# A change to a kernel

A Trainium2 kernel in Tile. Each change is traced through the code before it is run; then its result is given, and at the end why.

## The inputs

From the reference program:

~~~python
D_MODEL = 1024
BATCH = 1
SEQ = 256
DEPTH = 2
N_MIXERS = 2
N_POOL_GROUPS = 4
POOL_GROUP = D_MODEL // N_POOL_GROUPS
POOL_WINDOWS = (2, 4, 8, 16)
N_HEADS = 16
QK_NOPE = 64
QK_ROPE = 32
V_HEAD = 64
Q_LORA = D_MODEL // 4
KV_LORA = D_MODEL // 8
ROPE_THETA = 10000.0
D_FF = 11 * D_MODEL // 4
Q_BLOCK = 128
EPS = 1e-6
N_MOD = 9
N_POOL_LAYERS = (DEPTH + 1) // 2
N_MLA_LAYERS = DEPTH // 2
ATTN_SCALE = (QK_NOPE + QK_ROPE) ** -0.5
kernel_name = "hybrid_pool_mla_macaron_encoder"
_drawn_inputs = setup_inputs
def setup_inputs(seed: int = 0) -> dict:
    key = jax.random.key(seed)
    ks = jax.random.split(key, 20)
    n = jax.random.normal
    f32 = jnp.float32
    return {
        "x": n(ks[0], (BATCH, SEQ, D_MODEL), f32),
        "c": n(ks[1], (BATCH, D_MODEL), f32),
        "ada_w": n(ks[2], (DEPTH, D_MODEL, N_MOD * D_MODEL), f32) * (0.5 * D_MODEL ** -0.5),
        "ada_b": n(ks[3], (DEPTH, N_MOD * D_MODEL), f32) * 0.01,
        "norm_g": 1.0 + 0.05 * n(ks[4], (DEPTH, 6, D_MODEL), f32),
        "ffn_w_in": n(ks[5], (DEPTH, 2, D_MODEL, 2 * D_FF), f32) * D_MODEL ** -0.5,
        "ffn_w_out": n(ks[6], (DEPTH, 2, D_FF, D_MODEL), f32) * D_FF ** -0.5,
        "pool_w": n(ks[7], (N_POOL_LAYERS, N_POOL_GROUPS, POOL_GROUP, POOL_GROUP), f32) * POOL_GROUP ** -0.5,
        "pool_b": n(ks[8], (N_POOL_LAYERS, N_POOL_GROUPS, POOL_GROUP), f32) * 0.01,
        "pool_scale": 1.0 + 0.05 * n(ks[9], (N_POOL_LAYERS, D_MODEL), f32),
        "mla_w_in": n(ks[10], (N_MLA_LAYERS, D_MODEL, Q_LORA + KV_LORA + QK_ROPE), f32) * D_MODEL ** -0.5,
        "mla_q_norm": 1.0 + 0.05 * n(ks[11], (N_MLA_LAYERS, Q_LORA), f32),
        "mla_kv_norm": 1.0 + 0.05 * n(ks[12], (N_MLA_LAYERS, KV_LORA), f32),
        "mla_w_uq": n(ks[13], (N_MLA_LAYERS, Q_LORA, N_HEADS, QK_NOPE + QK_ROPE), f32) * Q_LORA ** -0.5,
        "mla_w_uk": n(ks[14], (N_MLA_LAYERS, KV_LORA, N_HEADS, QK_NOPE), f32) * KV_LORA ** -0.5,
        "mla_w_uv": n(ks[15], (N_MLA_LAYERS, KV_LORA, N_HEADS, V_HEAD), f32) * KV_LORA ** -0.5,
        "mla_w_o": n(ks[16], (N_MLA_LAYERS, N_HEADS * V_HEAD, D_MODEL), f32) * (N_HEADS * V_HEAD) ** -0.5,
    }
def setup_inputs(seed=0):
    import zlib
    import numpy as np
    out = dict(_drawn_inputs(seed))
    spreads = {}
    factors = {'pool_b': 4.215, 'mla_q_norm': 5.6}
    for name, (base, spread) in spreads.items():
        noise = np.random.default_rng([zlib.crc32(name.encode()), seed]).standard_normal(out[name].shape)
        drawn = base * np.exp(spread * noise) if base else spread * noise
        out[name] = __import__('jax').numpy.asarray(drawn.astype(out[name].dtype))
    for name, factor in factors.items():
        out[name] = (out[name] * factor).astype(out[name].dtype)
    return out
~~~

## The kernel

This version passes the check below. Parts that the changes do not touch are left out, as marked.

~~~python
import math
from contextlib import ExitStack
import numpy as np
import concourse.bass as bass
import concourse.tile as tile
from concourse import mybir
from concourse.masks import make_identity
from concourse._compat import with_exitstack
F32 = mybir.dt.float32
F32R = mybir.dt.float32r
AF = mybir.ActivationFunctionType
ALU = mybir.AluOpType
AX = mybir.AxisListType
P = 128
D = 1024
S = 256
NT = S // P
KD = D // P
DFF = 2816
CW = 256
NCH = DFF // CW
# ... lines 22 to 56 left out
):
    nc = tc.nc
    PSUM = bass.MemoryType.PSUM
    cpool = ctx.enter_context(tc.tile_pool(name="const", bufs=1))
    hlp = ctx.enter_context(tc.tile_pool(name="hl", bufs=N_HL))
    rawp = ctx.enter_context(tc.tile_pool(name="raw", bufs=N_RAW))
    rowp = ctx.enter_context(tc.tile_pool(name="row", bufs=2))
    smallp = ctx.enter_context(tc.tile_pool(name="small", bufs=2))
    statp = ctx.enter_context(tc.tile_pool(name="stat", bufs=4))
    psum = ctx.enter_context(tc.tile_pool(name="psum", bufs=2, space=PSUM))
# ... lines 67 to 69 left out
        return rawp.tile([P, 2048], F32, tag="raw", name=name)
    def tr_tile(name):
        return psum.tile([P, 512], F32, tag="tr", name=name)
    def acc_tile(t, name):
        return [psum.tile([P, 512], F32, tag=f"acc{t}{hf}", name=f"{name}_{hf}", bufs=1) for hf in range(2)]
    def hT_tile(t, part, name):
        return rowp.tile([P, KD, P], F32R, tag=f"hT{part}{t}", name=name, bufs=1)
# ... lines 77 to 79 left out
    def mm3(ps, lh, ll, rh, rl, first, last):
        nc.tensor.matmul(ps, lhsT=lh, rhs=rh, start=first, stop=False)
        nc.tensor.matmul(ps, lhsT=lh, rhs=rl, start=False, stop=False)
        nc.tensor.matmul(ps, lhsT=ll, rhs=rh, start=False, stop=last)
    def warm(n, tag, bufs):
        scratch = psum.tile([P, 512], F32, tag=tag, name="warm", bufs=bufs)
# ... lines 86 to 90 left out
    c_col = cpool.tile([P, KD], F32, name="c_col")
    nc.sync.dma_start(c_col, c_in.rearrange("o (p k) -> p (o k)", k=KD))
# ... lines 93 to 104 left out
    sc = cpool.tile([P, KD], F32, name="sc")
# ... lines 106 to 133 left out
    class Bulk:
        def __init__(self):
# ... lines 136 to 140 left out
            self.after = []
        def add(self, key, load, high, low):
            self.tasks.append((key, load, high, low))
# ... lines 144 to 176 left out
        def low_part(self, key, a, b, last, *rest):
            i = self.index(key)
            self.tasks[i][3](a, b, *rest)
            if last:
                assert i == self.done
                self.done += 1
                self.advance()
# ... lines 184 to 191 left out
        def finish_pe(self, n=99):
            self.after += [f() for f in self.fin[:n]]
            self.fin = self.fin[n:]
        def finish(self, n=99):
            self.finish_pe(n)
            for f in self.after:
                f()
            self.after = []
    bulk = Bulk()
    def split_work(name, st, put, width=2048):
        def high(lo_=0, hi_=width):
            if lo_ == 0:
                st.append(hl_tile(f"{name}H"))
            nc.scalar.copy(st[1][:, lo_:hi_], st[0][:, lo_:hi_])
        put_done = []
        def low(lo_=0, hi_=width, engine=nc.vector):
            if not put_done:
                st.append(hl_tile(f"{name}L"))
            raw, h, lo = st
            engine.tensor_sub(lo[:, lo_:hi_], raw[:, lo_:hi_], h[:, lo_:hi_].bitcast(F32))
            if not put_done:
                put_done.append(put(h, lo))
        return high, low
    mods = {}
    held = {}
    def ada_vector(layer, m, finish, hold=None, prefetch=None):
        st = {}
        wv = ada_w[layer].rearrange("(p k) n -> p k n", k=KD)
        def load(q):
            def go():
                if q == 1 and prefetch is not None:
                    prefetch()
                raw = raw_tile(f"ada{layer}{m}{q}")
                nc.sync.dma_start(
                    raw.rearrange("p (k n) -> p k n", k=2), wv[:, 2 * q : 2 * q + 2, m * D : (m + 1) * D]
                )
                st[q] = raw
            return go
        def compute(q):
            def go(j0=0, j1=2, n0=0, n1=D):
                rv = st[q].rearrange("p (k n) -> p k n", k=2)
                if q == 0 and j0 == 0:
                    st["acc"] = rowp.tile([P, D], F32, tag="acc", name=f"aacc{layer}{m}", bufs=3)
                acc = st["acc"]
                for j in range(j0, j1):
                    ada_step(acc[:, n0:n1], rv[:, j, n0:n1], 2 * q + j)
                if q == 3 and j1 == 2:
                    if hold is None:
                        bulk.fin += finish.parts(acc) if hasattr(finish, "parts") else [lambda: finish(acc)]
                    else:
                        held[hold] = lambda *args: finish(acc, *args)
            return go
        return [(("ada", layer, m, q), load(q), None, compute(q)) for q in range(4)]
    def ada_half(layer, m, hf, accs, pieces=(1, 1)):
        st = {}
        wv = ada_w[layer].rearrange("(p k) n -> p k n", k=KD)
        c0 = m * D + hf * 512
        def load(q):
            def go():
                raw = raw_tile(f"adah{m}{hf}{q}")
                rv = raw.rearrange("p (k n) -> p k n", k=4)
                for k in range(0, 4, 4 // pieces[q]):
                    ks = slice(k, k + 4 // pieces[q])
# ... lines 255 to 257 left out
        def compute(q):
            def go():
                rv = st.pop(q).rearrange("p (k n) -> p k n", k=4)
                if m not in accs:
                    accs[m] = rowp.tile([P, D], F32, tag="acc", name=f"aacc{layer}{m}", bufs=3)
# ... lines 263 to 265 left out
                if q == 1:
                    bulk.fin.append(lambda: finish_cols(layer, m, range(hf * 4, hf * 4 + 4))(acc))
# ... lines 268 to 273 left out
            nc.vector.scalar_tensor_tensor(acc, w, sc[:, k : k + 1], acc, op0=ALU.mult, op1=ALU.add)
    def finish_cols(layer, m, js=range(KD)):
        def go(acc, ps=None):
            ps = tr_tile(f"ps_mod{layer}{m}") if ps is None else ps
            j0, n = js[0], len(js)
            for j in js:
                nc.tensor.matmul(
                    ps[:, j : j + 1],
                    lhsT=acc[:, (j - j0) * P : (j - j0 + 1) * P],
                    rhs=ones[:, 0:1],
                    start=True,
                    stop=True,
                )
            if (layer, m) not in mods:
                mods[layer, m] = cpool.tile([P, KD], F32, name=f"mod{layer}{m}")
            col = mods[layer, m][:, j0 : j0 + n]
            b = C_B + layer * 72 + m * KD + j0
            def after():
                nc.vector.tensor_add(col, ps[:, j0 : j0 + n], cols[:, b : b + n])
                if m % 3 == 1:
                    g = (layer * 6 + 2 * (m // 3)) * KD + j0
                    nc.vector.scalar_tensor_tensor(col, col, 1.0, cols[:, g : g + n], op0=ALU.add, op1=ALU.mult)
            return after
        return go
    def finish_turned(layer, m):
        def parts(acc):
            def part(hf):
                ps = tr_tile(f"ps_turn{layer}{m}{hf}")
                for j in range(4):
                    c0 = (hf * 4 + j) * P
                    nc.tensor.transpose(ps[:, j * P : (j + 1) * P], acc[:, c0 : c0 + P], ident)
                if hf == 0:
                    mods[layer, m] = cpool.tile([P, KD], F32, name=f"mod{layer}{m}")
                col = mods[layer, m]
                def after():
                    nc.vector.reduce_sum(col[:, hf * 4 : hf * 4 + 4], ps.rearrange("p (j q) -> p j q", j=4), axis=AX.X)
                    if hf == 1:
                        b = C_B + layer * 72 + m * KD
                        nc.vector.tensor_add(col, col, cols[:, b : b + KD])
                        if m % 3 == 1:
                            g = (layer * 6 + 2 * (m // 3)) * KD
                            nc.vector.scalar_tensor_tensor(
                                col, col, 1.0, cols[:, g : g + KD], op0=ALU.add, op1=ALU.mult
                            )
                return after
            return [lambda: part(0), lambda: part(1)]
        def finish(acc):
            raise AssertionError
        finish.parts = parts
        return finish
    def shift_scale(layer, sub, held_ones=()):
        pieces = []
        for m in (3 * sub, 3 * sub + 1):
            hold = m in held_ones
            pieces += ada_vector(layer, m, (finish_cols if hold else finish_turned)(layer, m), (layer, m) if hold else None)
        return pieces
    def reduce_held(layer, m, *bank):
        return held.pop((layer, m))(*bank)
    def gate(layer, sub, hold=None, in_parts=True):
        m = 3 * sub + 2
        rows = []
        def prefetch():
            for hf in range(2):
                for ap in (
                    ada_b[layer : layer + 1, m * D + hf * 512 : m * D + (hf + 1) * 512],
                    norm_g[layer, 2 * sub + 1 : 2 * sub + 2, hf * 512 : (hf + 1) * 512],
                ):
                    r = rowp.tile([P, 512], F32, tag="bc", name="bc", bufs=4)
                    nc.sync.dma_start(r, ap.to_broadcast([P, 512]))
                    rows.append(r)
        def half(acc, dst, hf, ps, halves=None, staged=None):
            sl = slice(hf * 512, (hf + 1) * 512)
            src = acc[:, hf * 512 : (hf + 1) * 512]
            if halves is None:
                nc.tensor.matmul(ps, lhsT=ones, rhs=src, start=True, stop=True)
            else:
                for i, part in enumerate(halves):
                    nc.tensor.matmul(ps, lhsT=ones_r, rhs=part, start=i == 0, stop=i == 1)
            if staged is not None:
                staged.append(lambda: nc.scalar.copy(dst[:, sl], ps))
            def after():
                nc.vector.tensor_add(dst[:, sl], ps if staged is None else dst[:, sl], rows[2 * hf])
                nc.vector.scalar_tensor_tensor(
                    dst[:, sl], dst[:, sl], 1.0, rows[2 * hf + 1], op0=ALU.add, op1=ALU.mult
                )
            return after
        def row_tile():
            mods[layer, m] = rowp.tile([P, D], F32, tag="G", name=f"G{layer}{sub}", bufs=1)
            return mods[layer, m]
        def finish(acc, banks, staged=None, turns=None):
            dst = row_tile()
            afters = [None, None]
            def sums(hf):
                afters[hf] = half(acc, dst, hf, banks[hf], staged=staged)
            if turns is None:
                sums(0)
                sums(1)
            else:
                turns += [lambda: sums(0), lambda: sums(1)]
            def after(halves):
                for hf in halves:
                    afters[hf]()
            return after
        def parts(acc):
            st = []
            def part(hf):
                if hf == 0:
                    st.append(row_tile())
                return half(acc, st[0], hf, tr_tile(f"ps_row{layer}{m}{hf}"), splits[hf])
            splits = [None, None]
            for hf in range(2) if in_parts else ():
                pair = [rowp.tile([P, 512], F32R, tag="hs", name=f"row{x}", bufs=4) for x in "HL"]
# ... lines 386 to 388 left out
        finish.parts = parts
        return ada_vector(layer, m, finish, hold, prefetch)
# ... lines 391 to 415 left out
    def post_add(t, y, norm, G, last=False):
        r, tmp, early = norm
        s2 = None if last else statp.tile([P, 2], F32, tag="ss", name="s2")
        for hf in range(2):
# ... lines 420 to 425 left out
            if last:
# ... lines 427 to 430 left out
    def post(t, y, weight, G, last=False):
        return post_add(t, y, post_norm(t, y, weight, G), G, last)
# ... lines 433 to 440 left out
    def turn_half(t, hf, xr, ps=None):
        ps = tr_tile(f"ps_h{t}{hf}") if ps is None else ps
# ... lines 443 to 446 left out
    def mod_half(t, hf, ps, hT, layer, sub, on_act, own=False):
# ... lines 448 to 476 left out
    def pre(t, xr, layer, sub, mid=nop, banks=(None, None)):
        hT = new_hT(t)
        h0, l0, _ = mod_half(t, 0, turn_half(t, 0, xr, banks[0]), hT, layer, sub, True)
        h1, l1, _ = mod_half(t, 1, turn_half(t, 1, xr, banks[1]), hT, layer, sub, False)
# ... lines 481 to 486 left out
    class FFN:
# ... lines 488 to 497 left out
        def task_in(self, c, q):
            st = []
            def load():
                raw = raw_tile(f"wi{c}{q}")
                self.load_in(raw, c, q)
                st.append(raw)
# ... lines 504 to 512 left out
        def task_out(self, c):
            wo = ffn_w_out[self.layer, self.fi].rearrange("(a p) d -> p a d", p=P)
            st = []
            def load():
                raw = raw_tile(f"wo{c}")
                nc.sync.dma_start(raw.rearrange("p (a d) -> p a d", a=2), wo[:, 2 * c : 2 * c + 2, :])
                st.append(raw)
# ... lines 520 to 522 left out
        def plan(self, ada, first_chunk=0, extra_out=None, last=NCH - 1):
            ada = list(ada)
            slots = list(range(max(2, first_chunk - 1), last))
            per = {c: len(ada) * (i + 1) // len(slots) - len(ada) * i // len(slots) for i, c in enumerate(slots)}
            seq = []
            take = lambda n: [ada.pop(0) for _ in range(min(n, len(ada)))]
            if extra_out is not None:
                seq += [self.task_out(extra_out)]
            for c in range(first_chunk, NCH):
                if c == 2:
                    seq += [self.task_out(1)]
                seq += [self.task_in(c, 0), self.task_in(c, 1)]
                n = per.get(c - 1, 0)
                seq += take(n // 2)
                if c > 0 and c != 2:
                    seq += [self.task_out(c - 1)]
                seq += take(n - n // 2)
            seq += take(len(ada)) + [self.task_out(NCH - 1)]
            for t in seq:
                bulk.add(*t)
# ... lines 543 to 550 left out
        def mm_in(self, ps, c, t, hT, ks):
            hh, hl = hT
            for k in ks:
                wh, wl = self.wi[c, k // 4]
                mm3(ps, hh[:, k, :], hl[:, k, :], wh[:, k % 4, :], wl[:, k % 4, :], k == 0, k == KD - 1)
# ... lines 556 to 561 left out
        def inn(self, c, t, hT, mid=nop):
            ps = psum.tile([P, 512], F32, tag="in", name=f"in{c}{t}")
            self.mm_in(ps, c, t, hT, range(4))
            mid()
            self.mm_in(ps, c, t, hT, range(4, KD))
# ... lines 567 to 576 left out
        def outt(self, c, t, mid=nop):
            if t not in self.acc:
                self.acc[t] = acc_tile(t, f"acc{t}")
            acc = self.acc[t]
            gh, gl = self.st.pop((c, t))
# ... lines 582 to 596 left out
        def head(self, hT0, chain1):
# ... lines 598 to 608 left out
            bulk.low_part(wo0, 0, 1024, False)
            next(c1)
            bulk.low_part(wo0, 1024, 2048, True)
# ... lines 612 to 627 left out
        def head_first(self, hT, h0, halves):
            pss = {}
            for c in range(3):
                if c > 0:
                    a = acc_tile(c - 1, f"first{c}")
                for t in range(NT):
                    pss[c, t] = psum.tile([P, 512], F32, tag="in", name=f"in0{t}") if c == 0 else a[t]
# ... lines 635 to 642 left out
            def rest(c, t):
                if c == 0:
                    hh, hl = hT[t]
                    wh, wl = self.wi[0, 1]
                    for lh, w in ((hh, wh), (hl, wh), (hh, wl)):
                        for k in range(4, KD):
                            nc.tensor.matmul(
                                pss[c, t], lhsT=lh[:, k, :], rhs=w[:, k % 4, :], start=False,
                                stop=lh is hh and w is wl and k == KD - 1,
                            )
                else:
                    self.mm_in(pss[c, t], c, t, hT[t], range(4, KD))
# ... lines 655 to 683 left out
        def unit(self, c, t, hT):
# ... lines 685 to 694 left out
            self.pend_out.append(self.pend_tr.pop(0))
            self.pend_tr.append((c, t))
            if len(self.pend_out) > 1:
                self.outt(*self.pend_out.pop(0))
            bulk.finish(min(summed, 1))
# ... lines 700 to 703 left out
        def tail(self, hT, post0, pre0, after, next_weights, nxt=None, between=nop, between2=(nop, nop), silu_done=nop):
# ... lines 705 to 708 left out
            while len(self.pend_out) > 1:
                self.outt(*self.pend_out.pop(0))
# ... lines 711 to 714 left out
            bulk.finish()
# ... lines 716 to 726 left out
            xr = after(s2)
# ... lines 728 to 738 left out
    def pool_task():
        st = []
        def load():
# ... lines 742 to 745 left out
            st.append(raw)
        def put(h, lo):
            pool_st["w"] = (h.rearrange("p (k n) -> p k n", k=KD), lo.rearrange("p (k n) -> p k n", k=KD))
# ... lines 749 to 756 left out
    def pool_map(t, hT):
# ... lines 758 to 761 left out
        for hf in range(2):
            ps = psum.tile([P, 512], F32, tag="in", name=f"z{t}{hf}")
# ... lines 764 to 771 left out
            copies.append((z[:, sl], ps))
        return copies
    def pool_bias(t):
        acc = acc_tile(t, f"accp{t}")
# ... lines 776 to 784 left out
    def pool_mix(acc, t, tt, groups=range(NG)):
# ... lines 786 to 793 left out
    def pool_scale_rows(t, acc, halves=(0, 1)):
# ... lines 795 to 801 left out
    mla = {}
    def mla_tasks():
        wv = mla_w_in.rearrange("(k p) n -> p k n", p=P)
        n_in = 4 * WIN_COLS
        def add(key, fill, width, put):
            st = []
            def load():
                raw = raw_tile(key)
                fill(raw)
                st.append(raw)
            bulk.add((key,), load, *split_work(key, st, put, width))
        for q in range(2):
            add(
# ... lines 815 to 819 left out
                lambda h, lo, q=q: mla.__setitem__(
# ... lines 821 to 830 left out
        add("mukv", fill_ukv, 2048, lambda h, lo: mla.__setitem__("ukv", (h, lo)))
        for q in range(2):
            add(
# ... lines 834 to 836 left out
                lambda h, lo, q=q: mla.__setitem__(("uq", q), (h, lo)),
            )
        wov = mla_w_o.rearrange("(j p) d -> p j d", p=P)
        for q in range(4):
            add(
# ... lines 842 to 846 left out
                lambda h, lo, q=q: mla.__setitem__(
# ... lines 848 to 850 left out
    def mla_consts():
        mla["ktab"] = cpool.tile([P, NT, 64], F32, name="ktabs")
        nc.sync.dma_start(mla["ktab"], ktab)
    def mla_query_consts():
        mla["qtab"] = [smallp.tile([P, S], F32, tag="sil", name=f"qtab{a}") for a in range(2)]
        for a in range(2):
            nc.sync.dma_start(mla["qtab"][a], qtab[:, a, :])
    def mla_latents(t, hT, mid=nop, low_last=False):
        hh, hl = hT
        ps = psum.tile([P, 512], F32, tag="in", name=f"lat{t}")
        for half in range(2):
            if half == 1:
                mid()
            wh, wl = mla["win", half]
# ... lines 865 to 882 left out
    def mla_latents_norm(t, ps, ss):
# ... lines 884 to 887 left out
        cn = rowp.tile([P, 512], F32, tag="hs", name=f"cn{t}", bufs=4)
        kr = statp.tile([P, 64], F32, tag="kr", name="kr", bufs=2)
        nc.vector.tensor_mul(kr, ps[:, QL + KVL : WIN_COLS], mla["ktab"][:, t, :])
        def scale():
            nc.vector.tensor_scalar(cn[:, :QL], ps[:, :QL], r[:, 0:1], None, op0=ALU.mult)
            nc.scalar.activation(cn[:, QL : QL + KVL], ps[:, QL : QL + KVL], AF.Copy, scale=r[:, 1:2])
            nc.vector.tensor_add(
                cn[:, QL + KVL : 512].rearrange("p (r n) -> p r n", r=4),
                kr[:, 0:32].unsqueeze(1).to_broadcast([P, 4, 32]),
                kr[:, 32:64].unsqueeze(1).to_broadcast([P, 4, 32]),
            )
        return cn, scale
    def mla_latT(t, cn):
        if t == 0:
            lats = [rowp.tile([P, D], F32R, tag="acc", name=f"latT{i}", bufs=3) for i in range(2)]
            mla["latT"] = lats
        lq, lk = mla["latT"]
        ts = slice(t * P, (t + 1) * P)
        cqh = lq[:, 0:512].rearrange("p (k q) -> p k q", k=2)
        cql = lq[:, 512:1024].rearrange("p (k q) -> p k q", k=2)
        ckh, ckl = lk[:, 0:256], lk[:, 256:512]
        krh, krl = lk[:, 512:768], lk[:, 768:1024]
        pt = tr_tile(f"ps_lat{t}")
        for j in (0, 1, 2, 3):
            nc.tensor.transpose(pt[:, j * P : (j + 1) * P], cn[:, j * P : (j + 1) * P], ident)
        cs = rowp.tile([P, 512], F32, tag="hs", name=f"cs{t}", bufs=4)
        nc.vector.tensor_mul(
            cs[:, : 3 * P].rearrange("p (j q) -> p j q", j=3),
            pt[:, : 3 * P].rearrange("p (j q) -> p j q", j=3),
            cols[:, C_Q : C_Q + 3].unsqueeze(2).to_broadcast([P, 3, P]),
        )
        split(ckh[:, ts], ckl[:, ts], cs[:, 2 * P : 3 * P])
        split(krh[:, ts], krl[:, ts], pt[:, 3 * P :])
        split(cqh[:, :, ts], cql[:, :, ts], cs[:, : 2 * P].rearrange("p (k q) -> p k q", k=2))
        mla.update(cq=(cqh, cql), ck=(ckh, ckl), kr=(krh, krl))
    def mla_values(t):
        ckh, ckl = mla["ck"]
        uh, ul = mla["ukv"]
        ts = slice(t * P, (t + 1) * P)
        v = rowp.tile([P, D], F32, tag=f"hTH{t}", name=f"v{t}", bufs=1)
        mla["v", t] = v
        copies = []
        pss = acc_tile(1, f"v{t}")
        for hf in range(2):
            sl = slice(hf * 512, (hf + 1) * 512)
            wsl = slice(1024 + hf * 512, 1024 + (hf + 1) * 512)
            ps = pss[hf]
            mm3(ps, ckh[:, ts], ckl[:, ts], uh[:, wsl], ul[:, wsl], True, True)
            put = nc.scalar.copy if hf == 0 else nc.vector.tensor_copy
            copies.append(lambda put=put, sl=sl, ps=ps: put(v[:, sl], ps))
        return copies
# ... lines 939 to 945 stand in the diff
        kt = [
            rowp.tile([P, KD, P], F32R, tag=f"hTL{s}", name=f"kT{s}", bufs=1)
            .rearrange("p j q -> p (j q)")
            .rearrange("p (h x n) -> p h x n", h=2, x=2)
            for s in range(2)
        ]
        def rotary_keys(s):
            for x, kr_x in enumerate(mla["kr"]):
                nc.vector.tensor_copy(kt[s][64:128, 0, x, :], kr_x[64:128, :].bitcast(F32))
                nc.scalar.copy(kt[s][0:64, 1, x, :], kr_x[0:64, :].bitcast(F32))
        oTh = hl_tile("oTH").rearrange("p (j q) -> p j q", j=KD)
        oTl = hl_tile("oTL").rearrange("p (j q) -> p j q", j=KD)
        mla["o"] = (oTh, oTl)
        accs = {}
        st = {}
        LATE = HEADS - 3
        def att(i, h):
            if i not in accs:
                accs[i] = acc_tile(i, f"att{i}")
            return accs[i][h % 2]
        def pe_k(h):
            pr = h // 2
            ps = tr_tile(f"ps_k{pr}")
            wsl = slice(pr * P, (pr + 1) * P)
            mm3(ps[:, :S], uh[:, wsl], ul[:, wsl], ckh, ckl, True, True)
            st["k", pr] = ps
        def k_high(h):
            pr, s = h // 2, (h // 2) % 2
            for o in range(2):
                b = slice(o * 64, o * 64 + 64)
                nc.scalar.copy(kt[s][b, o, 0, :], st["k", pr][b, :S])
        def k_low(h):
            pr, s = h // 2, (h // 2) % 2
            ps = st.pop(("k", pr))
            for o in range(2):
                b = slice(o * 64, o * 64 + 64)
                nc.vector.tensor_sub(kt[s][b, o, 1, :], ps[b, :S], kt[s][b, o, 0, :].bitcast(F32))
        def pe_q(h):
            ps = tr_tile(f"ps_q{h}")
            wsl = slice(h * P, (h + 1) * P)
            for k in range(2):
                wh, wl = mla["uq", k]
                mm3(ps[:, :S], wh[:, wsl], wl[:, wsl], cqh[:, k, :], cql[:, k, :], k == 0, k == 1)
            st["q", h] = ps
        def q_mod(h):
            qm = smallp.tile([P, S], F32, tag="g", name=f"qm{h}")
            nc.vector.tensor_mul(qm, st["q", h][:, :S], mla["qtab"][h % 2])
            st["q", h] = qm
        def q_high(h):
            qh = smallp.tile([P, S], F32R, tag="gH", name=f"qh{h}", bufs=3)
            nc.scalar.copy(qh, st["q", h])
            st["qh", h] = qh
        def q_low(h):
            ql = smallp.tile([P, S], F32R, tag="gL", name=f"ql{h}", bufs=3)
            nc.vector.tensor_sub(ql, st["q", h], st["qh", h].bitcast(F32))
            st["q", h] = (st.pop(("qh", h)), ql)
        def pe_s(h):
            s = (h // 2) % 2
            qh, ql = st.pop(("q", h))
            ps = psum.tile([P, 512], F32, tag="in", name=f"s{h}")
# ... lines 1006 to 1016 left out
        def s_exp(h):
            ps, nm = st.pop(("s", h)), st.pop(("nm", h))
# ... lines 1019 to 1022 left out
                    p[:, t * S : (t + 1) * S], ps[:, t * S : (t + 1) * S], AF.Exp, bias=nm[:, t : t + 1],
                    accum_out=sm[:, t : t + 1],
                )
            st["p", h] = (p, sm)
        def p_norm(h):
            p, sm = st["p", h]
            rs = statp.tile([P, 2], F32, tag="rs", name=f"rs{h}")
            nc.vector.reciprocal(rs, sm)
            nc.gpsimd.tensor_scalar(p[:, 0:S], p[:, 0:S], rs[:, 0:1], None, op0=ALU.mult)
            nc.vector.tensor_scalar(p[:, S : 2 * S], p[:, S : 2 * S], rs[:, 1:2], None, op0=ALU.mult)
            st["p", h] = p
        def pe_pt(h):
            p = st.pop(("p", h))
            ps = att(0, h) if h < LATE else tr_tile(f"pt{h}")
            pv = ps.rearrange("p (k q) -> p k q", k=2)
            for kk in range(2):
                for t in range(NT):
                    nc.tensor.transpose(
                        pv[:, kk, t * P : (t + 1) * P], p[:, t * S + kk * P : t * S + (kk + 1) * P], ident
                    )
            st["pt", h] = ps
        def pt_copy(h):
            if h % 2 == 0:
                st["pT", h // 2] = rowp.tile([P, 2, 2, S], F32, tag="xr", name=f"pT{h // 2}")
            nc.scalar.copy(st["pT", h // 2][:, h % 2], st.pop(("pt", h)).rearrange("p (k q) -> p k q", k=2))
        def pe_pv(h):
            pr = h // 2
            pT = st.pop(("pT", pr))
            ps = (att(1, pr) if h < LATE + 1 else psum.tile([P, 512], F32, tag="in", name=f"pv{h}"))[:, 0:S]
            for kk in range(2):
                for o in range(2):
                    nc.tensor.matmul(
                        ps[o * 64 : o * 64 + 64, :],
                        lhsT=mla["v", kk][:, pr * P + o * 64 : pr * P + o * 64 + 64],
                        rhs=pT[:, o, kk, :],
                        start=kk == 0,
                        stop=kk == 1,
                    )
            st["o", pr] = ps
        def o_high(h):
            nc.scalar.copy(oTh[:, h // 2, :], st["o", h // 2])
        def o_low(h):
            nc.vector.tensor_sub(oTl[:, h // 2, :], st.pop(("o", h // 2)), oTh[:, h // 2, :].bitcast(F32))
        def on(i, lag, f):
            if 0 <= i - lag < HEADS:
                f(i - lag)
        even = lambda f: (lambda h: f(h) if h % 2 == 0 else None)
        odd = lambda f: (lambda h: f(h) if h % 2 == 1 else None)
        rotary_keys(0)
        for i in range(HEADS + 7):
            on(i, 5, pt_copy)
            on(i, 6, odd(o_high))
# ... lines 1075 to 1080 stand in the diff
            on(i, 0, even(k_high))
            on(i, 0, q_mod)
            on(i, 4, pe_pt)
            if i == 0:
                rotary_keys(1)
            during_act(i)
            on(i, 5, odd(pe_pv))
            on(i, 2, s_exp)
            on(i, 6, odd(o_low))
            during(i)
            on(i, 0, q_high)
            on(i, 0, even(k_low))
    def mla_out(t, acc, js):
        oTh, oTl = mla["o"]
        ts = slice(t * P, (t + 1) * P)
        for j in js:
            wh, wl = mla["wo", j // 2]
            for lhs, rhs, f, l in (
                (oTh, wh, j == 0, False),
                (oTh, wl, False, False),
                (oTl, wh, False, j == KD - 1),
            ):
                for hf in range(2):
                    nc.tensor.matmul(
                        acc[hf],
                        lhsT=lhs[:, j, ts],
                        rhs=rhs[:, j % 2, hf * 512 : (hf + 1) * 512],
                        start=f,
                        stop=l,
                    )
    f0, f2, f3, f5 = FFN(0, 0), FFN(0, 1), FFN(1, 0), FFN(1, 1)
    accs = {}
    first = ada_half(0, 0, 0, accs) + ada_half(0, 1, 0, accs, (1, 2))
    with_load = lambda t, f: (t[0], lambda: (t[1](), f()), *t[2:])
    first[1] = with_load(first[1], lambda: load_x(0))
    first[2] = with_load(first[2], lambda: load_x(1))
    h01, h11 = ada_half(0, 0, 1, accs), ada_half(0, 1, 1, accs, (1, 2))
    first += [f0.task_in_whole(0, 0), h01[0], f0.task_in(1, 0), h01[1], *h11, f0.task_in_whole(2, 0)]
    ss1 = shift_scale(0, 1)
    first += [f0.task_in(0, 1), ss1[0], f0.task_in(1, 1), ss1[1], f0.task_in(2, 1), f0.task_out(0)]
    first += [ss1[2], f0.task_out(1), ss1[3], f0.task_in(3, 0), f0.task_in(3, 1)]
    for t_ in first:
        bulk.add(*t_)
    ss2 = shift_scale(0, 2, (6, 7))
    f0.plan(ss1[4:] + gate(0, 0, in_parts=False) + ss2[:4] + gate(0, 1, hold="pool") + ss2[4:6], first_chunk=4, extra_out=2)
    pool_task()
# ... lines 1127 to 1133 stand in the diff
        s2 = statp.tile([P, 2], F32, tag="ss", name="s2")
        for hf in range(2):
            sumsq_half(s2, xt[t][:, hf * 512 : (hf + 1) * 512], hf, 1.0 / 32.0)
        return s2
    def chain1_of(y, weight, G, layer, sub, ss=None):
        def gen():
            r = post_norm(1, y, weight, G, ss=ss)
            yield
            s2 = post_add(1, y, r, G)
            yield
            xr = pre_xr(1, s2)
            yield
            yield pre(1, xr, layer, sub, banks=acc_tile(1, "ps_h1"))
        return gen
    def ffn(f, hT0, chain1, layer, sub, nlayer, nsub, next_weights, nxt=None, silu_done=nop):
        hT1 = f.head(hT0, chain1)
        f.body(2, [hT0, hT1])
        return ffn_tail(f, [hT0, hT1], layer, sub, nlayer, nsub, next_weights, nxt, silu_done=silu_done)
    def ffn_tail(f, hT, layer, sub, nlayer, nsub, next_weights, nxt=None, between=nop, between2=(nop, nop), silu_done=nop):
        G = lambda: mods[layer, 3 * sub + 2]
        return f.tail(
            hT,
            lambda acc: post(0, acc, 0.5, G()),
            lambda xr: pre(0, xr, nlayer, nsub),
            lambda s2: pre_xr(0, s2),
            next_weights,
            nxt,
            between,
            between2,
            silu_done,
        )
    bulk.until(("adah", 0, 0, 1))
    turn_g()
    turn_b()
    bulk.finish_pe()
    s20 = first_rstd(0)
    xr0 = pre_xr(0, s20)
    bulk.until(("adah", 1, 0, 0))
    bulk.finish()
    s21 = first_rstd(1)
    xr1 = pre_xr(1, s21)
    hT = [new_hT(0), new_hT(1)]
    turned = [turn_half(0, 0, xr0)]
    warm(6, "acc11", 1)
    turned += [turn_half(1, 0, xr1, psum.tile([P, 512], F32, tag="acc10", name="ps_h10", bufs=1))]
    warm(4, "acc11", 1)
    bulk.until(("adah", 1, 0, 1))
    bulk.finish()
    parts = [mod_half(t, 0, ps, hT[t], 0, 0, t == 1) for t, ps in enumerate(turned)]
    def first_halves():
        bulk.until(("adah", 0, 1, 0))
# ... lines 1185 to 1191 left out
        bulk.finish()
# ... lines 1193 to 1197 left out
        bulk.finish()
# ... lines 1199 to 1216 left out
    def last_ada2():
        pool_consts()
        bulk.low_part(ada2, 1, 2, True, 512, D)
    hT0 = ffn_tail(
        f0, hT, 0, 0, 0, 1, to_pool,
        between=lambda: bulk.low_part(ada2, 0, 1, False),
        between2=(lambda: bulk.low_part(ada2, 1, 2, False, 0, 512), last_ada2),
# ... lines 1224 to 1230 left out
    rows_of_gate = held["pool"]([psum.tile([P, 512], F32, tag="in", name=f"ps_row{hf}") for hf in range(2)])
# ... lines 1232 to 1236 left out
    bulk.low_part(ada3, 0, 1, False)
    f2.high_in(0, 0)
    hT1 = pre(1, xr, 0, 1)
    accp1 = pool_bias(1)
    (dst0, src0), (dst1, src1) = pool_map(1, hT1)
    bulk.low_part(ada3, 1, 2, True)
    f2.high_in(0, 1)
    nc.scalar.copy(dst0, src0)
    nc.scalar.copy(dst1, src1)
    f2.need_in(0, 1)
    f2.high_in(1, 0)
    pool_mix(accp1, 1, 0, (0, 1))
    pool_mix(accp0, 0, 1)
    pool_mix(accp1, 1, 0, (2, 3))
    pool_mix(accp1, 1, 1)
    more = warm(0, "in", 2)
    after = [reduce_held(0, 6)]
    more(2)
    after += [reduce_held(0, 7)]
    more(6)
    y0 = pool_scale_rows(0, accp0)
    r = post_norm(0, y0, 1.0, mods[0, 5], (0,))
    s2 = post_add(0, y0, r, mods[0, 5])
    y1 = pool_scale_rows(1, accp1, (0,))
    xr = pre_xr(0, s2)
    pool_scale_rows(1, accp1, (1,))
    ss = post_sq(y1, 1.0)
    for f in after:
        f()
    hT0 = pre(0, xr, 0, 2)
    more(6)
    def next_f3():
        f3.need_in(0, 1)
    hT0 = ffn(f2, hT0, chain1_of(y1, 1.0, mods[0, 5], 0, 2, ss), 0, 2, 1, 0, next_f3, ("wi", 1, 0, 1, 0))
    def next_mla():
        bulk.until(("mwi1",))
        mla_consts()
    hT0 = ffn(f3, hT0, chain1_of(f2.acc[1], 0.5, mods[0, 8], 1, 0), 1, 0, 1, 1, next_mla, silu_done=lambda: preload(AF.Exp))
    acc1 = f3.acc[1]
    def wide(n, scratch):
        for _ in range(n):
            nc.tensor.matmul(scratch, lhsT=ident, rhs=xt[0][:, 0:512], start=True, stop=True)
    lat0 = mla_latents(0, hT0)
    mla_query_consts()
    r = post_norm(1, acc1, 0.5, mods[1, 2])
    bulk.high(("mukv",))
    s2 = post_add(1, acc1, r, mods[1, 2])
    bulk.low_part(("mukv",), 1024, 2048, False)
    bulk.high_part(("muq0",), 0, 1024)
    stage, turns = [], []
    rows_of_gate = held["mla"](acc_tile(0, "gate_rows"), stage, turns)
    turns[0]()
    xr = pre_scale(1, rstd(s2, 1.0), 1)
    ss0 = mla_latents_sq(lat0)
    bulk.low_part(("muq0",), 0, 512, False)
# ... lines 1292 to 1299 stand in the diff
    l0()
    scale0()
# ... lines 1302 to 1339 stand in the diff
            mla_out(0, out_acc[0], range(0, 4))
            bulk.until(("mwo2",))
            rows_of_gate([0])
        elif i == HEADS + 3:
            bulk.until(("mwo3",))
            rows_of_gate([1])
            f5.high_in(0, 0)
# ... lines 1347 to 1353 stand in the diff
    r = post_norm(0, acc0, 1.0, mods[1, 5])
    s2 = post_add(0, acc0, r, mods[1, 5])
    acc1 = acc_tile(1, "accm1")
    mla_out(1, acc1, range(0, 6))
    f5.high_in(0, 1)
    xr = pre_xr(0, s2)
    f5.need_in(0, 1)
    f5.high_in(1, 0)
    hT0 = pre(0, xr, 1, 2)
    mla_out(1, acc1, range(6, 8))
    hT1 = f5.head(hT0, chain1_of(acc1, 1.0, mods[1, 5], 1, 2))
    f5.body(2, [hT0, hT1])
    f5.tail([hT0, hT1], lambda acc: post(0, acc, 0.5, mods[1, 8], True), nop, nop, nop)
    post(1, f5.acc[1], 0.5, mods[1, 8], True)
def _shape_constants():
    f = np.float32
    t = np.arange(S)
    mix = np.zeros((S, NG, S), f)
    for g, w in enumerate((2, 4, 8, 16)):
        hi = np.clip(t + w // 2, 0, S)
        lo = np.clip(t - w // 2, 0, S)
        inside = (t[:, None] >= lo[None, :]) & (t[:, None] < hi[None, :])
        mix[:, g, :] = inside / (hi - lo)[None, :].astype(f) - np.eye(S, dtype=f)
    inv = (1.0 / (10000.0 ** (np.arange(0, 32, 2, dtype=f) / f(32)))).astype(f)
    ang = np.arange(S, dtype=f)[:, None] * inv[None, :]
    cos, sin = np.cos(ang).astype(f), np.sin(ang).astype(f)
    ktab = np.concatenate([cos, cos, -sin, sin], axis=1).reshape(NT, P, 64).transpose(1, 0, 2)
    rope = np.concatenate([cos, cos, -sin, sin], axis=1).T
    one = np.ones((64, S), f)
    scale = f(96.0**-0.5)
    qtab = np.stack([np.concatenate([one, rope]), np.concatenate([rope, one])], axis=1) * scale
    return (
        np.ascontiguousarray(mix.reshape(S, NG * S)),
        np.ascontiguousarray(qtab.astype(f)),
        np.ascontiguousarray(ktab),
    )
_INS = [
    "x", "c", "ada_w", "ada_b", "norm_g", "ffn_w_in", "ffn_w_out", "pool_w", "pool_b", "pool_scale",
    "mla_w_in", "mla_q_norm", "mla_kv_norm", "mla_w_uq", "mla_w_uk", "mla_w_uv", "mla_w_o",
    "mix", "qtab", "ktab",
]
def kernel(**inputs):
    import concourse.bacc as _bacc
    import concourse.tile as _tile
    from concourse.bass_utils import run_bass_kernel_spmd as _run
    host = {k: np.asarray(v) for k, v in inputs.items()}
    host["mix"], host["qtab"], host["ktab"] = _shape_constants()
    wi = host["mla_w_in"][0]
    host["mla_w_in"] = np.concatenate([wi, wi[:, 400:416], wi[:, 384:400]], axis=1)
    uq = host["mla_w_uq"][0]
    nope, rope = uq[:, :, :64], np.concatenate([uq[:, :, 64:], uq[:, :, 80:], uq[:, :, 64:80]], axis=2)
# ... lines 1405 to 1413 left out
    for name in _INS:
        a = np.ascontiguousarray(host[name])
        arrays[f"in_{name}_dram"] = a
        args.append(
            nc.dram_tensor(f"in_{name}_dram", a.shape, mybir.dt.from_np(a.dtype), kind="ExternalInput").ap()
        )
    args.append(nc.dram_tensor("out_0_dram", (1, S, D), F32, kind="ExternalOutput").ap())
# ... lines 1421 to 1424 left out
~~~

## The check

Each version is built for the chip and then run in the instruction-level simulator with its race detector on. The run must end, and the outputs must be finite and agree with the reference within bounds. A version can fail by a data race, a semaphore race, a deadlock, NaN or inf, wrong values, a read of memory that it has not written, or a refusal by the build. The simulator fills memory that was never written with NaN and refuses most reads of bytes that still belong to an earlier tile. Tile gives a tile its slot at its first write; tiles of one tag take their slots in the order in which the code first writes them, while other ready work may be reordered; a deadlock over slots is found when the kernel is built.

## Change 1, to the kernel above

~~~diff
--- before.py
+++ after.py
@@ -939,7 +939,7 @@
     def preload(func):
         t = statp.tile([P, 1], F32, tag="preload", name="preload")
         nc.scalar.activation(t, mhalf, func)
-    def mla_heads(during_act, during):
+    def mla_heads(during_pe, during_act, during):
         cqh, cql = mla["cq"]
         ckh, ckl = mla["ck"]
         uh, ul = mla["ukv"]
@@ -1075,6 +1075,7 @@
             on(i, 2, pe_s)
             on(i, 0, even(pe_k))
             on(i, 0, pe_q)
+            during_pe(i)
             on(i, 2, s_max)
             on(i, 1, q_low)
             on(i, 3, p_norm)
@@ -1127,7 +1128,7 @@
     for t_ in ss2[6:]:
         bulk.add(*t_)
     f2.plan(gate(0, 2) + shift_scale(1, 0) + shift_scale(1, 1))
-    f3.plan(gate(1, 0) + shift_scale(1, 2) + gate(1, 1, hold="mla"))
+    f3.plan(gate(1, 0) + shift_scale(1, 2, (7,)) + gate(1, 1, hold="mla"))
     mla_tasks()
     f5.plan(gate(1, 2), last=NCH - 3)
     def first_rstd(t):
@@ -1292,8 +1293,7 @@
     hT1 = new_hT(1)
     h0, l0, _ = mod_half(1, 0, turn_half(1, 0, xr), hT1, 1, 1, False, True)
     h1, l1, _ = mod_half(1, 1, turn_half(1, 1, xr), hT1, 1, 1, True, True)
-    turns[1]()
-    wide(1, psum.tile([P, 512], F32, tag="in", name="wide"))
+    after = reduce_held(1, 7, psum.tile([P, 512], F32, tag="in", name="ps_mod17"))
     cn0, scale0 = mla_latents_norm(0, lat0, ss0)
     h0()
     h1()
@@ -1302,38 +1302,40 @@
     l1()
     bulk.high_part(("muq1",), 0, 1024)
     bulk.high_part(("muq0",), 1024, 2048)
+    bulk.low_part(("muq0",), 512, 1024, False)
+    bulk.low_part(("muq1",), 0, 512, False)
     lat1 = mla_latents(1, hT1, lambda: mla_latT(0, cn0), True)
     bulk.low_part(("mukv",), 0, 1024, True)
-    for f in stage:
-        f()
+    stage[0]()
     v0 = mla_values(0)
     ss1 = mla_latents_sq(lat1)
     cn1, scale1 = mla_latents_norm(1, lat1, ss1)
     for f in v0:
         f()
     scale1()
-    bulk.low_part(("muq1",), 0, 512, False)
+    bulk.low_part(("muq1",), 512, 1024, False)
     bulk.high_part(("muq1",), 1024, 2048)
+    turns[1]()
     wide(3, psum.tile([P, 512], F32, tag="in", name="wide"))
+    after()
+    stage[1]()
     mla_latT(1, cn1)
     out_acc = {}
+    def during_pe(i):
+        if i == 2:
+            out_acc["v"] = mla_values(1)
     def during_act(i):
-        if 6 <= i < 14:
-            n, piece = divmod(i - 6, 4)
+        n, piece = (i - 2) // 4, (i - 2) % 4
+        if n in (0, 1):
             bulk.high_part((f"mwo{n}",), piece * 512, piece * 512 + 512)
     def during(i):
-        if i == 1:
-            out_acc["v"] = mla_values(1)
-        elif i == 2:
+        if i == 2:
             for f in out_acc.pop("v"):
                 f()
-            bulk.low_part(("muq0",), 512, 1024, False)
-        elif i == 3:
-            bulk.low_part(("muq1",), 512, 1024, False)
         elif i in (4, 5):
             bulk.low_part((f"muq{i - 4}",), 1024, 2048, True)
-        elif 7 <= i < 15:
-            m, last = divmod(i - 7, 4)
+        if 6 <= i < 14:
+            m, last = divmod(i - 6, 4)
             bulk.low_part((f"mwo{m}",), last * 512, last * 512 + 512, last == 3, nc.gpsimd)
         elif i == HEADS + 2:
             out_acc[0] = acc_tile(0, "accm0")
@@ -1347,7 +1349,7 @@
         elif i == HEADS + 5:
             mla_out(0, out_acc[0], range(4, 7))
             preload(AF.Silu)
-    mla_heads(during_act, during)
+    mla_heads(during_pe, during_act, during)
     acc0 = out_acc[0]
     mla_out(0, acc0, range(7, 8))
     f5.need_in(0, 0)
~~~

### Trace

1. The hunks, in order.
   - `mla_heads` gains `during_pe`, called after `pe_q` and before `s_max`.
   - `f3.plan` holds (1,7): one "acc" slot (bufs=3) stays occupied longer, and `finish_cols` replaces `finish_turned`.
   - `turns[1]()` and a `wide` give way to `reduce_held(1, 7, ps_mod17)` on tag "in" (2 banks).
   - Low parts of muq0 512-1024 and muq1 0-512 move before `mla_latents(1)`; muq1 512-1024 moves before the heads. `stage` is run in two pieces, and `turns[1]`, `after()`, `stage[1]()` follow `scale1`.
   - `mla_values(1)` moves from trip 1 to trip 2. mwo0/mwo1 highs move to trips 2..9 and lows to 6..13.

2. Is the held closure called correctly? `shift_scale(1, 2, (7,))` gives m = 6, 7; for 7, `finish_cols(1, 7)` with hold key (1,7). `held[hold] = lambda *args: finish(acc, *args)`, so `reduce_held(1, 7, ps)` runs `go(acc, ps)`. That issues eight fp32 matmuls into columns 0..7, each with `start=True, stop=True`, then returns `after`. Each start clears bits of the bank and not data, as the Trainium skill's PSUM page states, and nothing accumulates here, so all eight columns stay. `after()` reads only `ps[:, 0:8]`, all written. m % 3 = 1, so the norm scale is applied as `finish_turned` did. The sum over partitions is the same quantity by a different route. The name `after` formerly held a list that was already consumed.

3. Is mods (1,7) written before its reader? It serves layer 1 sub 2, read in `pre(0, xr, 1, 2)` after the heads. `after()` runs before `mla_latT(1, cn1)`. Closed.

4. Do three "acc" slots suffice? First writes run: a(1,2), a(1,6), a(1,7), a(1,5), latT0, latT1. With a(1,2) reduced, a(1,6), a(1,7), a(1,5) fill the slots. a(1,6) is summed through `bulk.fin`, and the tail calls `bulk.finish()`. latT0 takes that slot. latT1 needs another: a(1,7)'s last reader is `reduce_held`, issued before `mla_latents(1, ...)`, whose `mid` is `mla_latT(0, cn0)`. a(1,5) stays live until `turns[1]()`, now after latT, but latT0 and latT1 already have the other two. The next "acc" user is gate(1,2) in f5, after the heads. No cycle. Had (1,7) been reduced after latT, latT's second tile would have had to wait until `turns[1]()` or that reduction freed a slot; its placement avoids that wait.

5. "in" banks: lat0, ps_mod17, lat1, wide, then scores. lat0 is read by `mla_latents_norm(0...)` and `scale0()`, both before lat1, so lat1 gets that bank. `wide` comes when ps_mod17 still awaits `after()`. Is there a cycle? lat1's readers end with `scale1()`, issued before `wide`, so one bank is free. Even if `wide` took the other, `after()` waits only on the eight matmuls of step 2, and no vector instruction ahead of it needs `wide`. Scores for head 0 come at trip 2, after both are released.

6. Gate rows: `rows_of_gate` gets `acc_tile(0, "gate_rows")`. `sums(hf)` appends to `staged` when run, so after `turns[0]()` the list has one entry and `stage[0]()` is valid; `stage[1]()` follows `turns[1]()`. Bank acc01 is written by `turns[1]` and read by `stage[1]`. Between `stage[0]()` and `turns[1]()`, `mla_values(0)` uses acc10 and acc11. The next user of acc01 is `att(0, 1)` in `pe_pt(1)` at trip 5. Rows in G are finished by `rows_of_gate([0])` and `([1])` at trips 18 and 19. Closed.

7. Low parts of muq: are highs first? `high_part(muq0, 0, 1024)` and `high_part(muq1, 0, 1024)` both precede the moved lows. `low` for muq1 makes its tile at its first call, (0, 512), still with `lo_=0`. `last` calls keep the order mukv, then muq0 at trip 4, muq1 at trip 5, meeting `assert i == self.done`. `pe_q(h)` reads columns 128h..128h+127: heads 0..7 need 0..1023, now all written before trip 0; head 8 at trip 8 needs 1024..., written in trips 4 and 5. Closed.

8. mwo by trips. Trip 0 and 1: n = -1, nothing. Trip 2: n=0, piece 0, columns 0..511. Trip 5: piece 3. Trip 6: high mwo1 piece 0, low mwo0 piece 0. Trip 9: low mwo0 piece 3, last. Trip 10: n=2, no high; low mwo1 piece 0. Trip 13: last. Each low trails its high by four trips. The `if` after `elif i in (4, 5)` starts a fresh chain, and `elif i == HEADS + 2` still hangs on it. The last flag at 9 follows muq1's at 5, so the done order holds.

9. Is mwo0's raw tile loaded at trip 2? `Bulk.advance` is left out. The passing code already takes a high of muq1 while mukv is not done, which shows at least three raw tiles in flight from the done index. At trip 2 done stands at muq0, so muq0, muq1, mwo0 lie within the same reach. At trip 6 done stands at mwo0, so mwo1 is nearer still.

10. "hl" slots: N_HL is left out. Around lat1 the live set is four mwi, two mukv, four muq: 10. In the heads it peaks at mukv 2, muq 4, mwo0 2, mwo1 2, oT 2: 12. The earlier version reaches the same 12 at trip 11, when mwo1L is first written. What changes is order: mwo1H is now first written before oTH (trip 6 against 7). With 12 slots nothing waits. With fewer than ten, oTH would wait for mukv or muq, read until trips 14 and 15, while the att banks wait on `o_high`; that chain could close. Whether N_HL is below 12 is not printed, and `head_first` consuming three chunks of `wi` suggests a generous count. This stays the residual risk.

11. `mla_values(1)` at trip 2: ck for t=1 comes from `mla_latT(1, cn1)` before the heads. acc10/acc11 were last read by v0's copies. Copies run in `during(2)`; `out_acc["v"]` is set earlier in the same trip and popped there. First use of `att(1, 0)` and `mla["v", 1]` is `pe_pv(1)` at trip 6. No two engines share those banks unsynchronised, since Tile serialises two engines' accesses within one tile, and the next tile of a one-slot tag waits for the earlier tile's accesses. The gpsimd low parts are SBUF only, raw minus high, legal for that engine.

12. Weighing: every moved access found its writer first. The riskiest new access is latT1's claim on the third "acc" slot with two sums held, closed by `after = reduce_held(1, 7, ...)` preceding `mla_latents(1, ...)`. The unprinted N_HL leaves a slot deadlock possible but unsupported. The forecast is a pass.

Verdict before the run: it passes the check (chance of passing: 84 in 100).

### Result

The version passed the check.

## Why change 1 passed

A near version deadlocked:

~~~text
DeadlockException: Deadlock detected!
Tile mwo1_5206 (needed by I-5207, InstDMACopy from kernel.py::844) is waiting for a slot of tag 'raw' of pool 'raw' (bufs=4); all of that tag's slots are held by mukv_4822, muq0_4877, muq1_4918, mwo0_4924.
Tile latT0_5178 (needed by I-5191, InstTensorCopy from kernel.py::78) is waiting for a slot of tag 'acc' of pool 'row' (bufs=3); all of that tag's slots are held by aacc16_4121, aacc17_4381, latT1_5179.
Tile ps_mod1_0_5237 (needed by I-5239, InstMatmult from kernel.py::280) is waiting for a slot of tag 'acc00' of pool 'psum' (bufs=1); all of that tag's slots are held by gate_rows_0_5103.
[cut]
~~~

From that version to this one (the hunks that bear on the fault; 2 others are left out):

~~~diff
--- before.py
+++ after.py
@@ -1130,5 +1129,5 @@
         bulk.add(*t_)
     f2.plan(gate(0, 2) + shift_scale(1, 0) + shift_scale(1, 1))
-    f3.plan(gate(1, 0) + shift_scale(1, 2, (6, 7)) + gate(1, 1, hold="mla"))
+    f3.plan(gate(1, 0) + shift_scale(1, 2, (7,)) + gate(1, 1, hold="mla"))
     mla_tasks()
     f5.plan(gate(1, 2), last=NCH - 3)
@@ -1295,6 +1294,5 @@
     h0, l0, _ = mod_half(1, 0, turn_half(1, 0, xr), hT1, 1, 1, False, True)
     h1, l1, _ = mod_half(1, 1, turn_half(1, 1, xr), hT1, 1, 1, True, True)
-    turns[1]()
-    wide(1, psum.tile([P, 512], F32, tag="in", name="wide"))
+    after = reduce_held(1, 7, psum.tile([P, 512], F32, tag="in", name="ps_mod17"))
     cn0, scale0 = mla_latents_norm(0, lat0, ss0)
     h0()
@@ -1319,15 +1316,12 @@
     bulk.low_part(("muq1",), 512, 1024, False)
     bulk.high_part(("muq1",), 1024, 2048)
-    banks = acc_tile(0, "ps_mod1")
-    after = [reduce_held(1, 7, banks[0])]
-    wide(1, psum.tile([P, 512], F32, tag="in", name="wide"))
-    after[0]()
+    turns[1]()
+    wide(3, psum.tile([P, 512], F32, tag="in", name="wide"))
+    after()
+    stage[1]()
     mla_latT(1, cn1)
-    after = [reduce_held(1, 6, banks[1], range(0, 4))]
     out_acc = {}
     def during_pe(i):
-        if i == 0:
-            after.append(reduce_held(1, 6, banks[1], range(4, KD)))
-        elif i == 2:
+        if i == 2:
             out_acc["v"] = mla_values(1)
     def during_act(i):
@@ -1337,6 +1331,4 @@
     def during(i):
         if i == 2:
-            for f in after:
-                f()
             for f in out_acc.pop("v"):
                 f()
~~~

The tightest place is tag `acc`, `bufs=3`. At `mla_latT(0, cn0)`, which runs as the `mid` of `mla_latents(1, ...)`, two new tiles are needed: `latT0` and `latT1`. The line `after = reduce_held(1, 7, psum.tile([P, 512], F32, tag="in", name="ps_mod17"))` stands before it and issues the last reads of aacc17. aacc16 is not held, since `shift_scale(1, 2, (7,))` leaves m = 6 to `bulk.fin`. Only aacc15 (the gate sum awaiting `turns[1]()`) stays live, so two slots come free.

The near version held both, `(6, 7)`, and put every `reduce_held` after `mla_latT(0, cn0)`: m = 7 after `scale1()`, m = 6 after `mla_latT(1, cn1)` and in trip 0. Its earlier `turns[1]()` freed only aacc15's slot. The message shows this: latT0 waits while aacc16, aacc17 and latT1 hold all three slots. The wait of ps_mod1_0 for `acc00` is a link of the same cycle: it is the bank of `reduce_held(1, 7, banks[0])`, whose matmuls would free aacc17, and gate_rows_0 still holds it; the repair gives that reduction an `in` bank. The wait of mwo1 for `raw` is likely a consequence; the message is cut and does not give the engine order that keeps gate_rows_0 from being released.

The rule, a tag's slot count against tiles whose last reader is issued later, comes from the code and the message. That deadlock arose in the build, so no program reached a chip.

The trace in hindsight. Step 4 decided it: it listed the `acc` tiles in order and noted that a(1,7) is read before `mla_latents(1, ...)`; its counterfactual is close to the near version's failure.

Step 4 is false in one detail: "latT0 takes that slot. latT1 needs another". `split(ckh[:, ts], ...)` comes first and `ckh` lies in `lk`, so latT1 is written first; the message agrees, with latT1 holding and latT0 waiting. The conclusion stands, since both need a slot. Step 12 repeats the slip where it names latT1's claim on the third slot; the later claim is latT0's.

Step 9 rested on the left-out `advance`; the message's `raw` list shows `bufs=4`, covering its three tiles. Step 10 guessed that `N_HL` is generous; the pass settles that its reordering does not deadlock, though the value stays unprinted.

To carry over. When a change holds an accumulator tile for a later reduction, list all tiles of its tag in first-write order and check that enough last reads are issued before the next first writes of that tag.
